# A change to a kernel

A Trainium2 kernel in Tile. Each change is traced through the code before it is run; then its result is given, and at the end why.

## The inputs

From the reference program:

~~~python
D_MODEL = 1024
BATCH = 1
SEQ = 512
DEPTH = 2
GRID_W = 64
CTX_LEN = 256
N_EVEN = (DEPTH + 1) // 2
N_ODD = DEPTH // 2
EPS = 1e-6
NEG_INF = -1e30
N_MOD = 6
ROPE_THETA = 10000.0
ROT_AXIS = 32
A_HEADS = 4
A_HD = 64
A_VD = 2 * A_HD
A_QK = A_HEADS * 2 * A_HD
A_V = A_HEADS * A_VD
Q_BLOCK = 128
B_HEADS = 4
B_DK = 128
B_DV = 128
B_W = B_HEADS * B_DV
B_CONV = 4
B_CHUNK = 64
C_WIDTH = 512
C_BLOCKS = 8
C_BD = C_WIDTH // C_BLOCKS
C_CONV = 4
C_POW = 8.0
D_HEADS = 8
D_KV = 2
D_GROUP = D_HEADS // D_KV
D_HD = 64
WINDOW = 128
D_BLOCK = 128
FFN = 2816
FFN_CONV = 3
EVEN_SPLIT = (A_QK, A_QK, A_V, 3 * B_W, B_W, 2 * B_HEADS, 2 * B_HEADS)
EVEN_IN = sum(EVEN_SPLIT)
EVEN_OUT = A_V + B_W
ODD_SPLIT = (C_WIDTH, C_WIDTH, D_HEADS * D_HD, D_KV * D_HD, D_KV * D_HD)
ODD_IN = sum(ODD_SPLIT)
ODD_OUT = C_WIDTH + D_HEADS * D_HD
kernel_name = 'hybrid_diffusion_prefix_backbone'
~~~

The reference program's inputs, by name, type and shape:

~~~text
x: float32 [1, 512, 1024]
c: float32 [1, 1024]
ctx: float32 [1, 256, 1024]
c_ctx: float32 [1024]
w_ada: float32 [2, 1024, 6144]
b_ada: float32 [2, 6144]
norm_mix: float32 [2, 1024]
norm_ffn: float32 [2, 1024]
ffn_w_up: float32 [2, 1024, 5632]
ffn_conv: float32 [2, 3, 5632]
ffn_w_down: float32 [2, 2816, 1024]
final_norm: float32 [1024]
ev_w_in: float32 [1, 1024, 3600]
ev_w_out: float32 [1, 1024, 1024]
diff_lambda: float32 [1, 4, 64]
diff_subln: float32 [1, 128]
gdn_conv: float32 [1, 4, 1536]
gdn_a_log: float32 [1, 2, 4]
gdn_dt_bias: float32 [1, 2, 4]
gdn_norm: float32 [1, 128]
od_w_in: float32 [1, 1024, 1792]
od_w_out: float32 [1, 1024, 1024]
lru_conv: float32 [1, 4, 512]
lru_conv_b: float32 [1, 512]
lru_wa: float32 [1, 2, 8, 64, 64]
lru_ba: float32 [1, 2, 512]
lru_wx: float32 [1, 2, 8, 64, 64]
lru_bx: float32 [1, 2, 512]
lru_lambda: float32 [1, 2, 512]
swa_sink: float32 [1, 8]
~~~

## The kernel

This version passes the check below. Parts that the changes do not touch are left out, as marked.

~~~python
import math
from contextlib import ExitStack, contextmanager
import numpy as np
import concourse.bass as bass
import concourse.tile as tile
from concourse import mybir
F32 = mybir.dt.float32
F32R = mybir.dt.float32r
BF16 = mybir.dt.bfloat16
AF = mybir.ActivationFunctionType
ALU = mybir.AluOpType
AX = mybir.AxisListType
PSUM = bass.MemoryType.PSUM
DRAM = bass.MemoryType.DRAM
P = 128
D = 1024
KT = D // P
NC = 256
NL = 512
T = NC + NL
NCH = T // P
FFN = 2816
NH = FFN // P
EPS = 1e-6
NEG = -1e30
BIG = 1024
C0 = NC
L0C = 2 * NC
_SM = {}
_NSM = 0
def _reg(name, n):
    global _NSM
    _SM[name] = (_NSM, n)
    _NSM += n
# ... lines 35 to 40 left out
_CN = {}
_NCN = 0
def _regc(name, n):
    global _NCN
    _CN[name] = (_NCN, n)
    _NCN += n
# ... lines 47 to 49 left out
def _consts():
    c = np.zeros((P, _NCN), np.float32)
    def put(n, v):
        o, w = _CN[n]
        c[:, o:o + w] = v
# ... lines 55 to 68 left out
    col = np.tile(np.arange(64, dtype=np.float32), NL // 64)
# ... lines 70 to 87 left out
SEGS0 = ((NC, T), (0, NC))
SEGS1 = ((NC, NC + 256), (NC + 256, T))
HALVES = ((0, T // 2), (T // 2, T))
def _mt(w, cols):
    n = len(cols) // P
    a = np.asarray(w)[:, cols]
    k = a.shape[0] // P
    return np.ascontiguousarray(a.reshape(k, P, n, P).transpose(2, 1, 0, 3))
def _fm(v):
    v = np.asarray(v).reshape(-1, P)
    return v.T
# ... lines 99 to 103 left out
    sm = np.zeros((P, _NSM), np.float32)
    def put(n, v):
        o, w = _SM[n]
        sm[:, o:o + w] = v
# ... lines 108 to 145 left out
    rows = np.concatenate([r(512)] + [np.concatenate([r(512 + h * 64, 512 + h * 64 + 64),
                                                      r(512 + (4 + h) * 64, 512 + (4 + h) * 64 + 64)]) for h in range(4)])
# ... lines 148 to 162 left out
    def __init__(self, t):
        self.t = t
    def __getitem__(self, i):
        return self.t[i[0], i[1].start - NC:i[1].stop - NC]
class Norm:
    def __init__(self, k, xs, alloc, small=0):
        self.small = small
        self.k, self.nc, self.xs, self.alloc = k, k.nc, xs, alloc
        self.acc = alloc([P, T], F32, "acc")
        self.r = k.slot([P, T], F32, "rstd", k.sp)
    def add(self, m, seg=(0, T)):
        nc, a = self.nc, slice(*seg)
        if m == 0:
            nc.scalar.activation(self.acc[:, a], self.xs[0][:, a], AF.Square)
            return
        self.sq = self.alloc([P, T], F32, "sq")
        nc.scalar.activation(self.sq[:, a], self.xs[m][:, a], AF.Square)
        if m < KT - 1:
            nc.vector.tensor_tensor(self.acc[:, a], self.acc[:, a], self.sq[:, a], op=ALU.add)
    def finish(self, ps, seg=(0, T), sq=None):
        sq = sq or self.sq
        if self.small:
            nc, k, (a, b) = self.nc, self.k, seg
            n = (b - a) // P
            st = k.small(n, "st")
            for i in range(n):
                t = slice(a + i * P, a + i * P + P)
                nc.tensor.matmul(ps[:, i:i + 1], self.acc[:, t], k.c("ones")[:, 0:1], start=True, stop=False)
                nc.tensor.matmul(ps[:, i:i + 1], sq[:, t], k.c("ones")[:, 0:1], start=False, stop=True)
            nc.scalar.activation(st, ps[:, 0:n], AF.Sqrt, bias=k.c("eps"), scale=1.0 / D)
            nc.vector.reciprocal(st, st)
            for i in range(n):
                o = 256 + a + i * P
                nc.tensor.matmul(ps[:, o:o + P], st[:, i:i + 1].to_broadcast([P, P]), k.c("ident"), start=True, stop=True)
            nc.scalar.activation(self.r[:, a:b], ps[:, 256 + a:256 + b], AF.Copy)
        else:
            nc, (a, b) = self.nc, seg
            for i, j in ((NC, T), (0, NC)):
                i, j = max(i, a), min(j, b)
                if i < j:
                    nc.tensor.matmul(ps[:, 256 + i:256 + j], self.k.c("ones"), self.acc[:, i:j], start=True, stop=False)
                    nc.tensor.matmul(ps[:, 256 + i:256 + j], self.k.c("ones"), sq[:, i:j], start=False, stop=True)
            self.k.rstd_from(ps[:, 256 + a:256 + b], b - a, 1.0 / D, self.r[:, a:b])
        return self.r
class K:
    def __init__(self, ctx, tc, ap, out, dbg=None):
# ... lines 209 to 217 left out
        self.cp = ctx.enter_context(tc.tile_pool(name="cp", bufs=1))
        self.wr = ctx.enter_context(tc.tile_pool(name="wr", bufs=WRAW))
        self.sp = ctx.enter_context(tc.tile_pool(name="sp", bufs=SLOTS))
        self.whl = ctx.enter_context(tc.tile_pool(name="whl", bufs=WHL))
        self.cur = self.sp
        self.smt = self.cp.tile([P, _NSM], F32, name="smt")
        self.cst = self.cp.tile([P, _NCN], F32, name="cst")
        nc.sync.dma_start(self.smt, ap["sm"])
        nc.scalar.dma_start(self.cst, ap["cst"])
    def nm(self, s):
        self.n += 1
        return f"{s}_{self.n}"
    def sm(self, name, i=None, n=1):
        o, w = _SM[name]
        return self.smt[:, o:o + w] if i is None else self.smt[:, o + i:o + i + n]
    def c(self, name):
        o, w = _CN[name]
        return self.cst[:, o:o + w]
    def slot(self, shape, dt=F32, nm="s", pool=None, **kw):
        return (pool or self.cur).tile(shape, dt, tag="s", name=self.nm(nm), **kw)
    @contextmanager
    def slots(self, nm, n):
        with self.tc.tile_pool(name=nm, bufs=n, reuse_waits="tile") as p:
            old, self.cur = self.cur, p
            yield p
            self.cur = old
    def small(self, n, nm="t"):
        return self.cp.tile([P, n], F32, name=self.nm(nm))
    def big(self, nm="big", tag="big"):
        return self.pp.tile([P, BIG], F32, tag=tag, bufs=self.pcfg[tag], name=self.nm(nm))
    def sml(self, nm="sml", tag="sml"):
        return self.pp.tile([P, 512], F32, tag=tag, bufs=self.pcfg[tag], name=self.nm(nm))
    def acc(self, nm, tag="big", halves=False):
        o = P if halves else 256
        return self.big(nm, tag)[:, o:o + T]
    def gs(self, nm="gs"):
        return self.sml(nm, "gs")
    @contextmanager
    def psum(self, nm, **cfg):
        with self.tc.tile_pool(name=nm, bufs=1, space=PSUM, reuse_waits="tile") as pp:
            old = getattr(self, "pp", None), getattr(self, "pcfg", None)
            self.pp, self.pcfg = pp, cfg
            yield
            self.pp, self.pcfg = old
    @contextmanager
    def third(self):
        with self.tc.tile_pool(name=self.nm("whx"), bufs=2, reuse_waits="tile") as self.whx:
            yield
        self.whx = None
    def dump(self, name, t):
        if name in self.dbg:
            self.nc.sync.dma_start(self.dbg[name], t)
    def wload(self, src, nk, w=P):
        nc = self.nc
        raw = self.wr.tile([P, nk, w], F32, tag="raw", bufs=WRAW, name=self.nm("raw"))
        nc.sync.dma_start(raw, src)
        step = 4 * P // w if w >= P else nk
        his, los = [], []
        for a in range(0, nk, step):
            b = min(a + step, nk)
            self.nw += 1
            pool, n = (self.whx, 2) if self.whx and self.nw % 6 >= 4 else (self.whl, WHL)
            hi = pool.tile([P, b - a, w], F32R, tag="hi", bufs=n, name=self.nm("hi"))
            lo = pool.tile([P, b - a, w], F32R, tag="lo", bufs=n, name=self.nm("lo"))
            nc.scalar.activation(hi, raw[:, a:b], AF.Copy)
            eng = nc.gpsimd if self.lopool and self.nw % self.lopool == 0 else nc.vector
            eng.tensor_tensor(lo, raw[:, a:b], hi.bitcast(F32), op=ALU.subtract)
            his += [hi[:, i, :] for i in range(b - a)]
            los += [lo[:, i, :] for i in range(b - a)]
        return his, los
    def mm3(self, W, xs, segs):
        nc = self.nc
        hi, lo = W
        last = len(xs) - 1
        for n, (xh, xl) in enumerate(xs):
            for ps, a, b in segs:
                nc.tensor.matmul(ps, hi[n], xh[:, a:b], start=n == 0, stop=False)
                nc.tensor.matmul(ps, hi[n], xl[:, a:b], start=False, stop=False)
            for ps, a, b in segs:
                nc.tensor.matmul(ps, lo[n], xh[:, a:b], start=False, stop=n == last)
    def mm3_joint(self, Ws, pss, xs, segs):
        nc = self.nc
        last = len(xs) - 1
        for a, b in segs:
            for n, (xh, xl) in enumerate(xs):
                for (hi, lo), ps in zip(Ws, pss):
                    o = ps[:, a:b]
                    nc.tensor.matmul(o, hi[n], xh[:, a:b], start=n == 0, stop=False)
                    nc.tensor.matmul(o, lo[n], xh[:, a:b], start=False, stop=False)
                    nc.tensor.matmul(o, hi[n], xl[:, a:b], start=False, stop=n == last)
    def proj_joint(self, srcs, u, segs, nm="pj", tag="big"):
        Ws = [self.wload(src, KT) for src in srcs]
        pss = [self.acc(nm, tag) for _ in srcs]
        self.mm3_joint(Ws, pss, u, segs)
        return pss
    def segs(self, ps, lat=True, cx=True):
        if lat and cx:
            return [(ps[:, a:b], a, b) for a, b in HALVES]
        return [(ps[:, a:b], a, b) for a, b in (((NC, T),) if lat else ()) + (((0, NC),) if cx else ())]
    def split(self, y, w=T, pool=None, hpool=None, hp=0, **kw):
        nc = self.nc
        h = self.slot([P, T], F32R, "h", pool or hpool, **kw)
        l = self.slot([P, T], F32R, "l", pool, **kw)
        a = T - w
        if hp:
            nc.gpsimd.tensor_copy(h[:, a:T], y)
        else:
            nc.scalar.activation(h[:, a:T], y, AF.Copy)
        nc.vector.tensor_tensor(l[:, a:T], y, h[:, a:T].bitcast(F32), op=ALU.subtract)
        return h, l
    def rstd_from(self, ps_ap, w, scale, out, lnbias=None):
        nc = self.nc
        nc.scalar.activation(out, ps_ap, AF.Ln, bias=self.c("eps"), scale=scale)
        if lnbias is None:
            nc.scalar.activation(out, out, AF.Exp, scale=-0.5)
        else:
            nc.scalar.activation(out, out, AF.Exp, scale=-0.5, bias=lnbias)
        return out
    def modulate(self, xs, A, B, r, segs=SEGS0, us=None, vp=None, mp=()):
        nc = self.nc
        for a, b in segs:
            st = 0 if a >= NC else 1
            for kt in range(KT):
                h, l = us[kt][0][:, a:b], us[kt][1][:, a:b]
                if vp is None:
                    v = self.slot([P, b - a], F32, "v")
                else:
                    v = vp.tile([P, NL], F32, tag="v", name=self.nm("v"), bufs=NV)[:, 0:b - a]
                Ak, Bk = A[st][:, kt:kt + 1], B[st][:, kt:kt + 1]
                if kt in mp:
                    nc.gpsimd.tensor_tensor(v, xs[kt][:, a:b], r[:, a:b], op=ALU.mult)
                    nc.scalar.activation(v, v, AF.Identity, bias=Bk, scale=Ak)
                    nc.scalar.activation(h, v, AF.Copy)
                    nc.gpsimd.tensor_tensor(l, v, h.bitcast(F32), op=ALU.subtract)
                    continue
                nc.vector.scalar_tensor_tensor(v, xs[kt][:, a:b], Ak, r[:, a:b], op0=ALU.mult, op1=ALU.mult)
                nc.scalar.activation(h, v, AF.Identity, bias=Bk)
                nc.vector.scalar_tensor_tensor(l, v, Bk, h.bitcast(F32), op0=ALU.add, op1=ALU.subtract)
        return us
    def useg(self, pool):
        return [(self.slot([P, T], F32R, "uh", pool), self.slot([P, T], F32R, "ul", pool)) for _ in range(KT)]
    def conv(self, ps, taps, pl, y, lat_only=False, bias=None, main=None):
        nc = self.nc
        k = len(taps)
        m = pl if main is None else main
        a0 = NC if lat_only else 0
        if bias is None:
            nc.scalar.activation(y[:, a0:T], ps[:, a0:T], AF.Copy, scale=taps[m])
        else:
            nc.scalar.activation(y[:, a0:T], ps[:, a0:T], AF.Identity, scale=taps[m], bias=bias)
        regs = ((NC, T),) if lat_only else ((0, NC), (NC, T))
        for i in range(k):
# ... lines 370 to 372 left out
            for a, b in regs:
                o0, o1 = max(a, a - s), min(b, b - s)
                nc.vector.scalar_tensor_tensor(y[:, o0:o1], ps[:, o0 + s:o1 + s], taps[i], y[:, o0:o1],
                                               op0=ALU.mult, op1=ALU.add)
    def log1p_exp_neg_abs(self, x, n, nm):
        nc = self.nc
        t = self.slot([P, 4, n], F32, nm)
        e, z, z2, q = (t[:, i, :] for i in range(4))
        nc.vector.tensor_scalar(e, x, -1.0, None, op0=ALU.mult)
        nc.vector.tensor_tensor(e, e, x, op=ALU.min)
        nc.scalar.activation(e, e, AF.Exp)
        nc.vector.tensor_scalar(q, e, 2.0, None, op0=ALU.add)
        nc.vector.reciprocal(q, q)
        nc.vector.tensor_tensor(z, e, q, op=ALU.mult)
        nc.vector.tensor_tensor(z2, z, z, op=ALU.mult)
        nc.vector.tensor_scalar(q, z2, 2.0 / 15.0, 2.0 / 13.0, op0=ALU.mult, op1=ALU.add)
        for cf in (2.0 / 11.0, 2.0 / 9.0, 2.0 / 7.0, 2.0 / 5.0, 2.0 / 3.0, 2.0):
            nc.vector.tensor_tensor(q, q, z2, op=ALU.mult)
            nc.vector.tensor_scalar(q, q, cf, None, op0=ALU.add)
        nc.vector.tensor_tensor(q, q, z, op=ALU.mult)
        return q
    def softplus(self, x, n, nm):
        nc = self.nc
        q = self.log1p_exp_neg_abs(x, n, nm)
        nc.vector.scalar_tensor_tensor(q, x, 0.0, q, op0=ALU.max, op1=ALU.add)
        return q
    def ada_init(self):
        nc = self.nc
        self.sv = self.small(16, "sv")
        nc.scalar.activation(self.sv, self.sm("c"), AF.Tanh, scale=0.5)
        nc.vector.scalar_tensor_tensor(self.sv, self.sv, 1.0, self.sm("c"), op0=ALU.add, op1=ALU.mult)
        nc.vector.tensor_scalar(self.sv, self.sv, 0.5, None, op0=ALU.mult)
        nl = self.small(8, "nl")
        nc.vector.tensor_scalar(nl, self.sm("llam"), -1.0, None, op0=ALU.mult)
        sp = self.softplus(nl, 8, "spl")
        self.Aneg = self.small(8, "Aneg")
        nc.vector.tensor_scalar(self.Aneg, sp, -4.0, None, op0=ALU.mult)
        self.Apos = self.small(8, "Apos")
        nc.vector.tensor_scalar(self.Apos, sp, 4.0, None, op0=ALU.mult)
        self.hb = self.small(16, "hb")
        o0 = _SM["lba"][0]
        nc.vector.tensor_scalar(self.hb, self.smt[:, o0:o0 + 16], 0.5, None, op0=ALU.mult)
        self.mod = [[self.small(48, f"mod{l}{s}") for s in range(2)] for l in range(2)]
    def ada0(self, j, tag="sml"):
        nc = self.nc
        ps = self.sml("adaps", tag)
        for half in range(4):
            raw = self.adp.tile([P, 2, 512], F32, tag="raw", bufs=NAD, name=self.nm("adaw"))
            nc.sync.dma_start(raw, self.ap["ada0"][j][:, half * 2:half * 2 + 2, :])
            for k in range(2):
                kt = half * 2 + k
                nc.tensor.matmul(ps[0:2, :], self.sv[:, 2 * kt:2 * kt + 2], raw[:, k, :], start=kt == 0, stop=kt == KT - 1)
        rows = self.cp.tile([2, 512], F32, tag="rows", name=self.nm("rows"), bufs=1)
        nc.scalar.activation(rows, ps[0:2, :], AF.Copy)
        p2 = ps
        for f in range(4):
            nc.tensor.matmul(p2[:, 2 * f:2 * f + 2], rows[:, f * P:(f + 1) * P], self.c("ident")[0:2, 0:2], start=True, stop=True)
        v = p2[:, 0:8].rearrange("p (f s) -> p s f", s=2)
        for s in range(2):
            nc.vector.tensor_tensor(self.mod[0][s][:, 4 * j:4 * j + 4], v[:, s, :], self.sm("b_ada0", 4 * j, 4), op=ALU.add)
    def srow_init(self, pool, silu=True):
        nc = self.nc
        t = pool.tile([P, 3, D], F32, tag="srow", name=self.nm("srow"), bufs=1)
        self.srow, self.junk = t[:, 0:2, :], t[:, 2, :]
        nc.sync.dma_start(self.srow.rearrange("p s d -> p (s d)"), self.ap["crow"].to_broadcast([P, 2 * D]))
        if silu:
            nc.scalar.activation(self.srow, self.srow, AF.Silu)
        else:
            for s in range(2):
                nc.scalar.activation(self.junk, self.srow[:, s, :], AF.Tanh, scale=0.5)
                nc.vector.tensor_scalar(self.srow[:, s, :], self.srow[:, s, :], 0.5, None, op0=ALU.mult)
                nc.vector.scalar_tensor_tensor(self.srow[:, s, :], self.junk, 1.0, self.srow[:, s, :], op0=ALU.add, op1=ALU.mult)
    def ada_vec(self, src, l, j, streams, pool, raw=None):
        nc = self.nc
        raw = raw or self.wr.tile([P, D], F32, tag="raw", bufs=WRAW, name=self.nm("ada1w"))
        self.aq.dma_start(raw, src)
        junk = self.junk
        col = lambda s: self.mod[l][s][:, j:j + 1]
        if pool:
            nc.gpsimd.tensor_tensor(junk, raw, self.srow[:, 0, :], op=ALU.mult)
            nc.scalar.activation(junk, junk, AF.Copy, accum_out=col(0))
        elif streams == 2:
            nc.vector.scalar_tensor_tensor(junk, raw, 1.0, self.srow[:, 0, :], op0=ALU.mult, op1=ALU.mult, accum_out=col(0))
        if streams == 2 or not pool:
            i = streams - 1
            nc.vector.scalar_tensor_tensor(raw, raw, 1.0, self.srow[:, i, :], op0=ALU.mult, op1=ALU.mult, accum_out=col(i))
    def ada0_next(self, n):
        for _ in range(n):
            j = self.a0next
            self.ada_vec(self.ap["ada0t"][j - 16], 0, j, 2, True)
            self.a0next += 1
    def ada_bias(self, l, j0, j1, streams=2):
        for s in range(streams):
            m = self.mod[l][s][:, j0:j1]
            self.nc.vector.tensor_tensor(m, m, self.sm(f"b_ada{l}", j0, j1 - j0), op=ALU.add)
    def AB(self, l, m, g, streams=2):
        nc = self.nc
        A, B = [], []
        for s in range(streams):
            a = self.small(8, "A")
            nc.vector.scalar_tensor_tensor(a, self.mod[l][s][:, 8 * (m + 1):8 * (m + 2)], 1.0, self.sm(g), op0=ALU.add, op1=ALU.mult)
            A.append(a)
            B.append(self.mod[l][s][:, 8 * m:8 * (m + 1)])
        return A, B
    def loadx(self, pool=None, eng=None):
        xs = []
        for kt in range(KT):
            x = self.slot([P, T], F32, "x", pool)
            (eng or self.nc.sync).dma_start(x, self.ap["xT"][:, kt, :])
            xs.append(x)
        return xs
    def resid(self, xs, m, ps, segs, l, mi):
        nc = self.nc
        for a, b in segs:
            nc.vector.scalar_tensor_tensor(xs[m][:, a:b], ps[:, a:b],
                                           self.mod[l][0 if a >= NC else 1][:, 8 * mi + m:8 * mi + m + 1],
                                           xs[m][:, a:b], op0=ALU.mult, op1=ALU.add)
    def headnorm(self, os, nrm, gain, extra=None):
# ... lines 491 to 501 left out
        for i, o in enumerate(os):
            nc.vector.scalar_tensor_tensor(o, o, gain, nrm[:, i, :], op0=ALU.mult, op1=ALU.mult)
            if extra is not None:
                nc.gpsimd.tensor_tensor(o, o, extra[i], op=ALU.mult)
    def lam_prep(self):
        nc = self.nc
        s1 = self.small(1, "s1")
        s2 = self.small(1, "s2")
        jk = self.slot([P, 64], F32, "jk")
        lv = self.sm("lamv")
        nc.vector.scalar_tensor_tensor(jk, lv[:, 0:64], 1.0, lv[:, 64:128], op0=ALU.mult, op1=ALU.mult, accum_out=s1)
        nc.vector.scalar_tensor_tensor(jk, lv[:, 128:192], 1.0, lv[:, 192:256], op0=ALU.mult, op1=ALU.mult, accum_out=s2)
        nc.scalar.activation(s1, s1, AF.Exp)
        nc.scalar.activation(s2, s2, AF.Exp)
        self.nlam = self.small(1, "nlam")
        nc.vector.tensor_tensor(self.nlam, s2, s1, op=ALU.subtract)
        lam_init = 0.8 - 0.6 * math.exp(0.0)
        nc.vector.tensor_scalar(self.nlam, self.nlam, -lam_init, None, op0=ALU.add)
        self.sg = self.small(1, "sg")
        nc.vector.tensor_scalar(self.sg, self.sm("subln"), 1.0 - lam_init, None, op0=ALU.mult)
    def attn_head(self, h, qk, Vh, o, pool, ae):
        nc = self.nc
        ident = self.c("ident")
        for (t0, nt, k1) in ((2, 2, T), (4, 2, T), (0, 2, NC)):
            nkt = k1 // P
            wts = [pool.tile([P, 3, 256], F32, tag="wT", name=self.nm("wT"), bufs=NWT) for _ in range((nkt + 2) // 3)]
            for qi in range(nt):
                qt = t0 + qi
                es = []
                st = pool.tile([P, 6], F32, tag="st", name=self.nm("st"), bufs=8)
                for m in range(2):
# ... lines 533 to 540 left out
                    e = ae.tile([P, T], F32, tag="e", name=self.nm("e"), bufs=NE)
# ... lines 542 to 546 left out
                for g in range(0, nkt, 3):
                    gn = min(3, nkt - g)
                    pt = self.sml("pT")
                    for j in range(gn):
                        nc.tensor.transpose(pt[:, j * P:j * P + P], es[0][:, (g + j) * P:(g + j + 1) * P], ident)
                    nc.scalar.activation(wts[g // 3][:, 0:gn, qi * P:qi * P + P],
                                         pt[:, 0:gn * P].rearrange("p (a b) -> p a b", a=gn), AF.Copy)
            po = self.sml("pav")
            for kt in range(nkt):
                nc.tensor.matmul(po[:, 0:nt * P], Vh[:, kt * P:kt * P + P], wts[kt // 3][:, kt % 3, 0:nt * P],
                                 start=kt == 0, stop=kt == nkt - 1)
            nc.scalar.activation(o[:, t0 * P:(t0 + nt) * P], po[:, 0:nt * P], AF.Copy)
    def gdn_scalars(self, ps):
        nc = self.nc
        ab = self.slot([16, T], F32, "ab")
        nc.vector.tensor_copy(ab, ps[0:16, :])
        pt = self.gs("abT")
        for c in range(NCH):
            nc.tensor.transpose(pt[:, 16 * c:16 * c + 16], ab[:, c * P:c * P + P], self.c("ident")[0:16, 0:16])
        v = pt[:, 0:96].rearrange("p (c s m) -> p s c m", s=2, m=8)
        t = self.slot([P, 2, 48], F32, "raw")
        a, b = t[:, 0, :], t[:, 1, :]
        m = "p (c m) -> p c m"
        b3, a3 = b.rearrange(m, m=8), a.rearrange(m, m=8)
        nc.vector.tensor_scalar(b3, v[:, 0], -1.0, None, op0=ALU.mult)
        for c in range(NCH):
            nc.vector.tensor_tensor(a3[:, c], v[:, 1, c], self.sm("dtb"), op=ALU.add)
        spb = self.softplus(b, 48, "spb")
        g = self.softplus(a, 48, "spg")
        ea = self.small(8, "ea")
        nc.scalar.activation(ea, self.sm("alog"), AF.Exp)
        g3 = g.rearrange(m, m=8)
        for c in range(NCH):
            nc.vector.scalar_tensor_tensor(g3[:, c], g3[:, c], -1.0, ea, op0=ALU.mult, op1=ALU.mult)
        pg = self.gs("G")
        nc.tensor.matmul(pg[:, 0:48], self.c("trif"), g, start=True, stop=True)
        nc.tensor.matmul(pg[:, 48:96], self.c("trir"), g, start=True, stop=True)
        nc.tensor.matmul(pg[:, 96:144], self.c("ones"), g, start=True, stop=True)
        nc.tensor.matmul(pg[:, 144:192], self.c("jrev"), spb, start=True, stop=True)
        G = self.small(48, "Gt")
        G3 = G.rearrange(m, m=8)
        for d in range(2):
            nc.vector.tensor_copy(G3[:, :, 4 * d:4 * d + 4], pg[:, 48 * d:48 * d + 48].rearrange(m, m=8)[:, :, 4 * d:4 * d + 4])
        nc.vector.tensor_copy(spb.rearrange(m, m=8)[:, :, 4:8], pg[:, 144:192].rearrange(m, m=8)[:, :, 4:8])
        self.gl = self.small(48, "gl")
        nc.scalar.activation(self.gl, pg[:, 96:144], AF.Exp)
        self.kds = self.small(48, "kds")
        nc.vector.tensor_tensor(self.kds, pg[:, 96:144], G, op=ALU.subtract)
        nc.vector.tensor_tensor(self.kds, self.kds, spb, op=ALU.subtract)
        nc.scalar.activation(self.kds, self.kds, AF.Exp)
        self.neg = self.small(48, "neg")
        nc.scalar.activation(self.neg, G, AF.Exp)
        nc.vector.tensor_scalar(self.neg, self.neg, -1.0, None, op0=ALU.mult)
        self.Gb = self.small(48, "Gb")
        nc.vector.tensor_tensor(self.Gb, G, spb, op=ALU.add)
        self.nGb = self.small(48, "nGb")
        nc.vector.tensor_scalar(self.nGb, self.Gb, -1.0, None, op0=ALU.mult)
        pr = self.gs("GT")
        nc.tensor.transpose(pr[0:48, 0:P], G, self.c("ident"))
        gt = self.slot([48, P], F32, "GT")
        nc.vector.tensor_copy(gt, pr[0:48, 0:P])
        self.gdr = self.dp.tile([48, P], F32, name="gdr")
        nc.sync.dma_start(self.gdr, gt)
    def col(self, t, n):
        d, h = n // 4, n % 4
        i = 8 * self.cs[d] + 4 * d + h
        return t[:, i:i + 1]
    def grow(self, dst):
        for d in range(2):
            i = 8 * self.cs[d] + 4 * d
            self.nc.sync.dma_start(dst[:, 4 * d:4 * d + 4, :], self.gdr[i:i + 4, :].unsqueeze(0).to_broadcast([P, 4, P]))
    def chunk(self, d):
        c = self.cs[d]
        return slice(c * P, c * P + P)
    def loc(self, t, d):
        v = t[:, :, self.chunk(d)]
        return v if d == 0 else v[:, :, ::-1]
    def gdn_init(self):
        nc, gp = self.nc, self.gp
        self.S = [gp.tile([P, 4, P], F32, name=f"S{d}") for d in range(2)]
        self.XT = gp.tile([P, 8, P], F32, name="XT")
        self.X64 = gp.tile([64, 8, 64], F32, name="X64")
        nc.gpsimd.memset(self.XT.rearrange("p n t -> p (n t)"), 0.0)
        nc.gpsimd.memset(self.X64.rearrange("p n t -> p (n t)"), 0.0)
        self.LTo = gp.tile([P, 8, 32], F32, name="LTo")
        nc.gpsimd.memset(self.LTo.rearrange("p n t -> p (n t)"), 0.0)
    def gdn_prep(self, s):
        nc, gp = self.nc, self.gp
        self.cs = (s, (1, 0, 5, 4, 3, 2)[s])
        qT, kT = self.qT, self.kT
        A = gp.tile([P, 8, P], F32, tag="A", name=self.nm("A"), bufs=2)
        self.grow(A)
        kr = gp.tile([P, 4, P], F32, tag="kr", name=self.nm("kr"), bufs=2)
        nc.scalar.activation(kr, self.loc(kT, 1), AF.Copy)
        kk = lambda n: kT[:, n, self.chunk(0)] if n < 4 else kr[:, n - 4, :]
        nc.gpsimd.tensor_tensor(A, A, self.c("mbf").unsqueeze(1).to_broadcast([P, 8, P]), op=ALU.add)
        for n in range(8):
            nc.scalar.activation(A[:, n, :], A[:, n, :], AF.Exp, bias=self.col(self.nGb, n))
        LT = gp.tile([P, 8, P], F32, tag="LT", name=self.nm("LT"), bufs=2)
        fl = lambda t: t.rearrange("p h t -> p (h t)")
        for d in range(2):
            pk = self.gs("kk")
            for h in range(4):
                nc.tensor.matmul(pk[:, h * P:h * P + P], kk(4 * d + h), kk(4 * d + h), start=True, stop=True)
            nc.vector.scalar_tensor_tensor(fl(LT[:, 4 * d:4 * d + 4, :]), pk, -1.0, fl(A[:, 4 * d:4 * d + 4, :]), op0=ALU.mult, op1=ALU.mult)
        LTd = gp.tile([P, 8, 32], F32, tag="LTd", name=self.nm("LTd"), bufs=1)
        blk = lambda b: slice(32 * b, 32 * b + 32)
        for b in range(4):
            nc.scalar.activation(LTd[blk(b)], LT[blk(b), :, blk(b)], AF.Copy)
        for d in range(2):
            pq = self.gs("qk")
            ql = self.loc(qT, d)
            for h in range(4):
                nc.tensor.matmul(pq[:, h * P:h * P + P], kk(4 * d + h), ql[:, h, :], start=True, stop=True)
            Ad = A[:, 4 * d:4 * d + 4, :]
            nc.vector.tensor_tensor(fl(Ad), pq, fl(Ad), op=ALU.mult)
        self.U[s] = (self.cs, A, kr, LT)
        self.Ll[s] = LTd
    def gdn_inv(self, s):
        nc, gp = self.nc, self.gp
# ... lines 667 to 669 left out
        Ll = gp.tile([P, 1056], F32, tag="Ll", name=self.nm("Ll"), bufs=1)
# ... lines 671 to 673 left out
        Xl = gp.tile([P, 288], F32, tag="Xl", name=self.nm("Xl"), bufs=1)
        nc.gpsimd.tensor_copy(Xl[:, 0:256], self.c("xinit"))
        pr = gp.tile([P, 2, 4, 16], F32, tag="pr", name=self.nm("pr"), bufs=1)
        X = Xl.rearrange("p (s x) -> p s x", s=2)[:, :, 0:128].rearrange("p s (a j) -> p s a j", j=32)
        L = Ll.rearrange("p (s x) -> p s x", s=2)
# ... lines 679 to 683 left out
        Xd = gp.tile([P, 8, 32], F32, tag="Xd", name=self.nm("Xd"), bufs=2)
        nc.vector.transpose(Xd.rearrange("p n (a g) -> p a n g", g=4), Xl[:, 0:256].rearrange("p (a b) -> p a b", b=32))
        XTd = gp.tile([P, 8, 32], F32, tag="XTd", name=self.nm("XTd"), bufs=2)
        nc.vector.transpose(XTd, Xd)
        blk = lambda b: slice(32 * b, 32 * b + 32)
        py = self.gs("lv0")
        py3 = py[:, 0:128].rearrange("p (n i) -> p n i", i=16)
        po3 = py[:, 128:256].rearrange("p (n i) -> p n i", i=16)
        Y0 = gp.tile([P, 8, 16], F32, tag="Y0", name=self.nm("Y0"), bufs=1)
# ... lines 693 to 702 left out
    def gdn_merge(self, s):
        nc, gp = self.nc, self.gp
# ... lines 705 to 713 left out
        Y = gp.tile([P, 8, 32], F32, tag="Y", name=self.nm("Y"), bufs=1)
# ... lines 715 to 731 left out
        lo, hi = slice(0, 64), slice(64, 128)
        pc = self.gs("lv2")
        pc3 = pc.rearrange("p (n i) -> p n i", i=64)
        Y2 = gp.tile([P, 8, 64], F32, tag="Y2", name=self.nm("Y2"), bufs=1)
# ... lines 736 to 743 left out
    def gdn_step(self, s):
        nc, gp = self.nc, self.gp
        self.cs, A, kr = self.U.pop(s)[:3]
        v = gp.tile([P, 2, 512], F32, tag="v", name=self.nm("v"), bufs=1)
        first, last = s == 0, s == NCH - 1
        kT, S = self.kT, self.S
# ... lines 750 to 752 left out
        B = gp.tile([P, 8, P], F32, tag="B", name=self.nm("B"), bufs=1)
        kd = gp.tile([P, 8, P], F32, tag="kd", name=self.nm("kd"), bufs=1)
# ... lines 755 to 768 left out
                    nc.tensor.transpose(ptk[:, hs(h)], kk(4 * d + h), self.c("ident"))
# ... lines 770 to 780 left out
        for d in range(2):
# ... lines 782 to 784 left out
            vn[d] = gp.tile([P, 4, P], F32, tag="vn", name=self.nm("vn"), bufs=2)
# ... lines 786 to 809 left out
    def proj(self, src, u, lat=True, cx=True, nm="pj", tag="big", segs=None):
        W = self.wload(src, KT)
        ps = self.acc(nm, tag, segs is None and lat and cx)
        self.mm3(W, u, self.segs(ps, lat, cx) if segs is None else [(ps[:, a:b], a, b) for a, b in segs])
        return ps
    def tanh_silu2(self, y, out=None):
        nc = self.nc
        th = self.slot([P, T], F32, "th")
        nc.scalar.activation(th, y, AF.Tanh, scale=0.5)
        nc.vector.scalar_tensor_tensor(y if out is None else out, th, 1.0, y, op0=ALU.add, op1=ALU.mult)
    def gdn_proj(self, j, u, silu=True):
        nc = self.nc
        gconv = self.sm("gconv")
        ps = self.proj(self.ap["w0"][j], u)
        y = self.slot([P, T], F32, "cv")
        self.conv(ps, [gconv[:, 4 * j + i:4 * j + i + 1] for i in range(4)], 2, y)
        if silu:
            nc.scalar.activation(y, y, AF.Silu)
        else:
            self.tanh_silu2(y)
        return y
    def gdn_qk(self, j0, dst, lnb, u):
        nc = self.nc
        ys = []
        for h in range(4):
            y = self.gdn_proj(j0 + h, u)
            ys.append(y)
            sq = self.slot([P, T], F32, "lsq")
            nc.scalar.activation(sq, y, AF.Square)
            for a, b in ((NC, T), (0, NC)):
                ps = self.gs("l2")
                nc.tensor.matmul(ps[:, 0:b - a], self.c("ones"), sq[:, a:b], start=True, stop=True)
                nc.vector.tensor_copy(dst[:, h, a:b], ps[:, 0:b - a])
        f = dst.rearrange("p h t -> p (h t)")
        self.rstd_from(f, 4 * T, 1.0, f, lnbias=lnb)
        for h in range(4):
            (nc.gpsimd if h % 2 else nc.vector).tensor_tensor(dst[:, h, :], ys[h], dst[:, h, :], op=ALU.mult)
    def gdn_v(self, h, u):
        nc = self.nc
        y = self.gdn_proj(8 + h, u, False)
        for g in range(2):
            pt = self.sml("vT")
            for i in range(3):
                c = 3 * g + i
                nc.tensor.transpose(pt[:, i * P:i * P + P], y[:, c * P:c * P + P], self.c("ident"))
            if g == 0:
                o = self.slot([P, NCH, P], F32, "vst")
            nc.scalar.activation(o[:, 3 * g:3 * g + 3, :], pt[:, 0:384].rearrange("p (a b) -> p a b", a=3), AF.Copy, scale=0.5)
        nc.sync.dma_start(self.vdr[:, :, h * P:h * P + P].rearrange("c t d -> t c d"), o)
    def rope(self, q, tmp, off=NC, eng=None):
        nc = self.nc
        lat = q[:, off:off + NL]
        nc.vector.stream_shuffle(tmp, lat, mask=[i + 16 if i < 16 else i - 16 for i in range(32)])
        (eng or nc.gpsimd).tensor_tensor(tmp, tmp, self.c("sin"), op=ALU.mult)
        nc.vector.tensor_tensor(lat, lat, self.c("cos"), op=ALU.mult)
        nc.vector.tensor_tensor(lat, lat, tmp, op=ALU.add)
    def halves(self, x, st, l, moves):
        nc = self.nc
        rows = (slice(0, 64), slice(64, P))
        for i, (me, other) in enumerate((rows, rows[::-1])):
            nc.scalar.activation(st[i][me], x[me], AF.Copy)
            lo = l[i] if isinstance(l, list) else l
            HE[i](nc).tensor_tensor(lo[me], x[me], st[i][me].bitcast(F32), op=ALU.subtract)
            dst, src = moves[i]
            HQ(nc).dma_start(dst[other], src[me])
    def attn_qk(self, i, u):
        nc = self.nc
        ps = self.proj(self.ap["w0"][12 + i], u)
        l = self.slot([P, T], F32R, "aq")
        t = l.bitcast(F32)
        nc.scalar.activation(t, ps, AF.Copy, scale=0.125 if i < 4 else 1.0)
        h = self.slot([P, T], F32R, "ah")
        self.rope(t, h.bitcast(F32)[:, 0:NL])
        nc.scalar.activation(h, t, AF.Copy)
        nc.gpsimd.tensor_tensor(l, t, h.bitcast(F32), op=ALU.subtract)
        nc.sync.dma_start(self.qdr[i, 0], h.bitcast(F32))
        nc.sync.dma_start(self.qdr[i, 1], t)
    def attn_load(self, h, at):
        nc = self.nc
        up, dn = slice(0, 64), slice(64, P)
        q, k = self.qdr[h], self.qdr[4 + h]
        r = []
        for half in (up, dn):
            for src in (((q, 0), (q, 1)), ((k, 0), (k, 0)), ((k, 1), (k, 1))):
                t = at.tile([P, T], F32R, tag="qk", name=self.nm("qk"), bufs=NQK)
                for o, (d, i) in zip((up, dn), src):
                    nc.gpsimd.dma_start(t[o], d[i, half])
                r.append(t)
        return r
    def attn_v(self, h, u):
        nc = self.nc
        ps = self.proj(self.ap["w0v"][h], u)
# ... lines 902 to 904 left out
        for g in range(2):
            pt = self.sml("vT")
            for i in range(3):
                c = 3 * g + i
                nc.tensor.transpose(pt[:, i * P:i * P + P], t[:, c * P:c * P + P], self.c("ident"))
            nc.scalar.activation(vh[:, 384 * g:384 * g + 384], pt[:, 0:384], AF.Copy)
        return vh
    def ynorm(self, os, gain, at, pool, extra=None, **kw):
        nrm = at.tile([P, 2, T], F32, tag="nrm", name=self.nm("nrm"), bufs=1)
        self.headnorm(os, nrm, gain, extra)
        return [self.split(o, pool=pool, **kw) for o in os]
    def layer0_mixer(self):
        nc, tc = self.nc, self.tc
        w0 = self.ap["w0"]
        with ExitStack() as es:
            self.dp = es.enter_context(tc.tile_pool(name="dram", bufs=1, space=DRAM))
            self.vdr = self.dp.tile([NCH, P, 512], F32, name="vdr")
            self.qdr = self.dp.tile([8, 2, P, T], F32, name="qdr")
            ga = es.enter_context(tc.tile_pool(name="ga", bufs=1, reuse_waits="tile"))
            with self.psum("ps0", big=2, sml=PSML, gs=4 - PSML):
                with self.slots("p1", 20), tc.tile_pool(name="adp", bufs=NAD, reuse_waits="tile") as self.adp:
                    xs = self.loadx(eng=nc.scalar)
                    for j in ADO[0]:
                        self.ada0(j, "gs")
                    nb = Norm(self, xs, self.slot, NS[0])
                    for m in range(KT):
                        nb.add(m)
                    r = nb.finish(self.big("rms"))
                    for j in ADO[1]:
                        self.ada0(j, "gs")
                    A, B = self.AB(0, 0, "nm0")
                    u = self.modulate(xs, A, B, r, us=self.useg(self.sp), mp=MPOOL[0])
                with tc.tile_pool(name="gp", bufs=1, reuse_waits="tile") as self.gp:
                    self.qT = self.gp.tile([P, 4, T], F32, name="qT")
                    self.kT = self.gp.tile([P, 4, T], F32, name="kT")
                    self.lam_prep()
                    self.srow_init(ga, False)
                    self.a0next = 16
                    self.gdn_qk(4, self.kT, None, u)
                    psab = self.acc("ab", halves=True)
                    self.mm3(self.wload(self.ap["w0ab"], KT, 16), u, [(psab[0:16, a:b], a, b) for a, b in HALVES])
                    self.gdn_scalars(psab)
                    self.gdn_qk(0, self.qT, self.c("lnq"), u)
                    self.gdn_init()
                    self.U, self.Ll, self.seen = {}, {}, set()
                    self.gdn_prep(0)
                    self.gdn_prep(1)
# ... lines 952 to 954 left out
                    for j in range(16, 40):
                        raw = self.gp.tile([P, D], F32, tag=("v", "B", "kd")[j % 3], name=self.nm("adaw"), bufs=1)
                        self.ada_vec(self.ap["ada0t"][j - 16], 0, j, 2, True, raw)
                    self.a0next = 40
                    self.ada_bias(0, 16, 40)
                    self.O = ga.tile([P, 4, T], F32, tag="srow", name="O", bufs=1)
# ... lines 961 to 970 left out
                    V = [self.attn_v(h, u) for h in range(4)]
            with self.psum("ps1", big=3, sml=2), tc.tile_pool(name="at", bufs=1, reuse_waits="tile") as at, \
                    tc.tile_pool(name="ae", bufs=1, reuse_waits="tile") as ae:
                oa = []
                yt = lambda tag, n, pool=at: pool.tile([P, T], F32, tag=tag, name=self.nm(tag), bufs=n)
                yt2 = lambda tag: at.tile([P, 2, T], F32, tag=tag, name=self.nm(tag), bufs=1)
                hg = self.small(1, "hg")
                nc.vector.tensor_scalar(hg, self.sm("gnorm"), 0.5, None, op0=ALU.mult)
                for h in range(4):
                    qk = self.attn_load(h, at)
# ... lines 981 to 999 left out
                def out0(m, seg):
                    ps = self.proj(self.ap["w0o"][m], ya, nm="wo", segs=[seg])
                    self.resid(xs, m, ps, [seg], l=0, mi=2)
                r = self.passes(SEGS0, nb, out0, DF[0])
        return xs, r
    def passes(self, segs, nb, step, df, tag="big"):
        wait = None
        for seg in segs:
            for m in range(KT):
                step(m, seg)
                nb.add(m, seg)
                if wait and m == df:
                    nb.finish(self.big("rms", tag), *wait)
                    wait = None
# ... lines 1014 to 1018 left out
    def ffn(self, l, xs, r, lat_only):
        with self.psum(f"psf{l}", big=4), ExitStack() as self.ctx2:
            return self.ffn_body(l, xs, r, lat_only)
    def ffn_body(self, l, xs, r, lat_only):
        nc = self.nc
        A, B = self.AB(l, 3, f"nf{l}", streams=1 if lat_only else 2)
        sg = SEGS1 if lat_only else SEGS0
        vp = self.ctx2.enter_context(self.tc.tile_pool(name=f"vp{l}", bufs=1, reuse_waits="tile"))
        if lat_only:
            up = self.ctx2.enter_context(self.tc.tile_pool(name="u1", bufs=1, reuse_waits="tile"))
            us = [tuple(Lat(up.tile([P, NL], F32R, name=f"u1{i}{kt}")) for i in range(2)) for kt in range(KT)]
        else:
            us = self.useg(self.ctx2.enter_context(self.tc.tile_pool(name="u0", bufs=2 * KT, reuse_waits="tile")))
        self.cur = self.ctx2.enter_context(self.tc.tile_pool(name=f"sf{l}", bufs=SFF, reuse_waits="tile"))
# ... lines 1033 to 1037 left out
        def down(gi, hs, m, segs):
            g0, gn = starts[gi], groups[gi]
            W = self.wload(self.ap[f"wd{l}"][m][:, g0:g0 + gn, :], gn)
            ps = self.acc("dn", halves=segs is SEGS0)
            self.mm3(W, hs, [(ps[:, a:b], a, b) for a, b in (HALVES if segs is SEGS0 else segs)])
            self.resid(xs, m, ps, segs, l, 5)
        if lat_only:
            self.ctx2.enter_context(self.third())
        self.fp = self.ctx2.enter_context(self.tc.tile_pool(name=f"fp{l}", bufs=1))
# ... lines 1047 to 1049 left out
        for gi, gn in enumerate(groups):
            hs = []
            for j in range(starts[gi], starts[gi] + gn):
# ... lines 1053 to 1056 left out
                for part in range(2):
                    ps = pss[part] if j == 0 else self.proj(srcs[part], u, True, not lat_only)
                    y = self.fp.tile([P, T], F32, tag="y", name=self.nm("y"), bufs=NY)
# ... lines 1060 to 1080 left out
    def layer1_mixer(self, xs, r):
        with self.slots("sl1", SL1) as self.ul1, self.psum("psl1", pj=2, sc=1, pt=1, po=1):
            return self.layer1_body(xs, r)
    def lru(self, ct, u):
        nc, lp = self.nc, self.lp
        lw = lp.tile([P, 4, P], F32, tag="lw", name=self.nm("lw"), bufs=2)
        nc.sync.dma_start(lw, self.ap["lw"][ct])
        lc = self.sm("lconv")
        ps = self.proj(self.ap["w1"][ct], u, tag="pj")
        xc = self.slot([P, T], F32, "xc")
        self.conv(ps, [lc[:, 4 * ct + i:4 * ct + i + 1] for i in range(4)], 2, xc, bias=self.sm("lconvb", ct))
        ps = self.proj(self.ap["w1"][10 + ct], u, cx=False, tag="pj")
# ... lines 1093 to 1104 left out
        zz = self.lp.tile([P, 2, T], F32, tag="lz", name=self.nm("lz"), bufs=1)
# ... lines 1106 to 1140 left out
    def swa_block(self, i, qs, kk, V):
        nc, lp = self.nc, self.lp
        kst, kl = kk
        lo, hi = max(i - 1, 0), min(i + 2, 4)
# ... lines 1145 to 1148 left out
        rs = lp.tile([P, 2, 8], F32, tag="rs1", name=self.nm("rs1"), bufs=2)
        for kv in range(2):
            ks = slice(64 * kv, 64 * kv + 64)
            for g in range(4):
# ... lines 1153 to 1165 left out
                st = lp.tile([P, 1], F32, tag="st1", name=self.nm("st1"), bufs=8)
                nc.vector.reduce_max(st[:, 0:1], ps[:, 256:257 + nk], axis=AX.X, negate=True)
                e = lp.tile([P, 641], F32, tag="e1", name=self.nm("e1"), bufs=2)
                nc.scalar.activation(e[:, 0:nk + 1], ps[:, 256:257 + nk], AF.Exp, bias=st[:, 0:1], accum_out=rs[:, 0, 2 * g + kv:2 * g + kv + 1])
                pT = lp.tile([P, 5, P], F32, tag="pT1", name=self.nm("pT1"), bufs=NPT)
# ... lines 1171 to 1174 left out
                        nc.tensor.transpose(pt[:, j * P:j * P + P], e[:, (g0 + j) * P:(g0 + j + 1) * P], self.c("ident"))
# ... lines 1176 to 1181 left out
        ot = lp.tile([P, 8, 64], F32, tag="ot1", name=self.nm("ot1"), bufs=1)
        nc.vector.tensor_tensor(ot, po.rearrange("p (a b) -> p a b", a=8), rs[:, 1, :].unsqueeze(2).to_broadcast([P, 8, 64]), op=ALU.mult)
        pt = self.sml("oT1", "pt")
        of = ot.rearrange("p a b -> p (a b)")
        for g in range(4):
            nc.tensor.transpose(pt[:, g * P:g * P + P], of[:, g * P:g * P + P], self.c("ident"))
# ... lines 1188 to 1191 left out
    def out1(self, xs, m, k, ys, segs):
        W = self.wload(self.ap["w1o"][m][:, k:k + 4, :], 4)
        ps = self.acc("wo1", "pj")
        self.mm3(W, ys, [(ps[:, a:b], a, b) for a, b in segs])
        self.resid(xs, m, ps, segs, l=1, mi=2)
    def layer1_body(self, xs, r):
        nc, tc = self.nc, self.tc
        A, B = self.AB(1, 0, "nm1")
        self.cur = self.sp
        w1 = self.ap["w1"]
        with tc.tile_pool(name="l1", bufs=1, reuse_waits="tile") as lp:
            self.lp = lp
            self.mk = lp.tile([P, 3, P], BF16, name="mk")
# ... lines 1205 to 1207 left out
            V = self.slot([P, NCH, P], F32, "V1")
# ... lines 1209 to 1223 left out
                    nc.tensor.transpose(pt[:, i * P:i * P + P], vT[:, c * P:c * P + P], self.c("ident"))
                nc.scalar.activation(V[:, 3 * g:3 * g + 3, :], pt[:, 0:384].rearrange("p (a b) -> p a b", a=3), AF.Copy)
            qs = [lp.tile([P, 4, NL], F32R, name=f"q1{i}") for i in range(2)]
# ... lines 1227 to 1246 left out
    def run(self):
# ... lines 1248 to 1250 left out
        xs, r = self.layer0_mixer()
# ... lines 1252 to 1258 left out
        r = self.ffn(1, xs, r, True)
        self.cur = self.sp
        for a, b in SEGS1:
            for kt in range(KT):
                y = self.slot([P, 256], F32, "fo")
                if kt in FPOOL:
                    nc.gpsimd.tensor_tensor(y, xs[kt][:, a:b], r[:, a:b], op=ALU.mult)
                    nc.scalar.activation(y, y, AF.Copy, scale=self.sm("fin", kt))
                else:
                    nc.vector.scalar_tensor_tensor(y, xs[kt][:, a:b], self.sm("fin", kt), r[:, a:b], op0=ALU.mult, op1=ALU.mult)
                nc.sync.dma_start(self.out[:, kt, a - NC:b - NC], y)
SLOTS = 22
NV = 2
AD0 = 1
AD1 = 7
OH = 0
GATES = ((0, 1), (2, 3), (), ())
NQK = 8
NE = 5
NWT = 3
ADS = 2
DF = (-1, -1, 1, 2)
LO = (0, 0)
QO = (0, 1, 2, 3)
RE = (1, 1)
HE = (lambda nc: nc.vector, lambda nc: nc.vector)
HQ = lambda nc: nc.gpsimd
NAD = 6
ADO = ((), (2, 3, 0, 1))
YS = ((0, 1, 2, 3), ())
FPOOL = (2, 5, 7)
NPT = 3
NS = (0, 0, 0, 1, 1)
PSML = 1
LOPOOL = 3
SFF = 7
SL1 = 17
NY = 4
WRAW = 3
WHL = 4
MPOOL = ((2, 5), (2, 5), (2, 5), (2, 5))
def build(tc, ap, out, dbg=None):
    with ExitStack() as ctx:
        K(ctx, tc, ap, out, dbg).run()
def kernel(**inputs):
    import concourse.bacc as _bacc
    from concourse.bass_utils import run_bass_kernel_spmd as _run
    arrays = {f"in_{k}": v for k, v in pack(inputs).items()}
    nc = _bacc.Bacc("TRN2", target_bir_lowering=False, num_devices=1)
    ap = {k[3:]: nc.dram_tensor(k, v.shape, mybir.dt.from_np(v.dtype), kind="ExternalInput").ap() for k, v in arrays.items()}
    out = nc.dram_tensor("out_0_dram", (P, KT, NL), F32, kind="ExternalOutput").ap()
    with tile.TileContext(nc) as tc:
        build(tc, ap, out)
    r = _run(nc, [arrays], core_ids=[0])
    got = np.asarray(r.results[0]["out_0_dram"])
    return np.ascontiguousarray(got.transpose(2, 1, 0).reshape(1, NL, D))
~~~

## The check

Each version is built for the chip and then run in the instruction-level simulator with its race detector on. The run must end, and the outputs must be finite and agree with the reference within bounds. A version can fail by a data race, a semaphore race, a deadlock, NaN or inf, wrong values, a read of memory that it has not written, or a refusal by the build. The simulator fills memory that was never written with NaN and refuses most reads of bytes that still belong to an earlier tile. Tile gives a tile its slot at its first write; tiles of one tag take their slots in the order in which the code first writes them, while other ready work may be reordered; a deadlock over slots is found when the kernel is built. The race detector takes semaphore waits and drains, with what follows from them, as order. Queue order serves between TensorE's matmuls and transposes, except in the row-tile case below; on another engine it does not order a compute instruction's write after an earlier compute instruction's read, whatever the distance. It also counts as data races, when nothing orders them, two engines on one PSUM bank and 32-partition quadrant, reads included; two matmuls from different row tiles of one tiling mode into one bank and quadrant; and two Pool instructions in which different Q7 cores both read or both write the same 16 partitions, the cores being counted from each operand's start partition. A wait on an engine's compute instruction covers its earlier compute instructions. Most reads of SBUF or PSUM bytes last written under another tensor's name are refused, padding included.

## Change 1, to the kernel above

~~~diff
--- before.py
+++ after.py
@@ -333,11 +333,11 @@
         else:
             nc.scalar.activation(out, out, AF.Exp, scale=-0.5, bias=lnbias)
         return out
-    def modulate(self, xs, A, B, r, segs=SEGS0, us=None, vp=None, mp=()):
+    def modulate(self, xs, A, B, r, segs=SEGS0, us=None, vp=None, mp=(), kts=range(KT)):
         nc = self.nc
         for a, b in segs:
             st = 0 if a >= NC else 1
-            for kt in range(KT):
+            for kt in kts:
                 h, l = us[kt][0][:, a:b], us[kt][1][:, a:b]
                 if vp is None:
                     v = self.slot([P, b - a], F32, "v")
@@ -391,11 +391,12 @@
             nc.vector.tensor_scalar(q, q, cf, None, op0=ALU.add)
         nc.vector.tensor_tensor(q, q, z, op=ALU.mult)
         return q
-    def softplus(self, x, n, nm):
+    def softplus(self, x, n, nm, out=None):
         nc = self.nc
         q = self.log1p_exp_neg_abs(x, n, nm)
-        nc.vector.scalar_tensor_tensor(q, x, 0.0, q, op0=ALU.max, op1=ALU.add)
-        return q
+        out = q if out is None else out
+        nc.vector.scalar_tensor_tensor(out, x, 0.0, q, op0=ALU.max, op1=ALU.add)
+        return out
     def ada_init(self):
         nc = self.nc
         self.sv = self.small(16, "sv")
@@ -421,13 +422,10 @@
             nc.sync.dma_start(raw, self.ap["ada0"][j][:, half * 2:half * 2 + 2, :])
             for k in range(2):
                 kt = half * 2 + k
-                nc.tensor.matmul(ps[0:2, :], self.sv[:, 2 * kt:2 * kt + 2], raw[:, k, :], start=kt == 0, stop=kt == KT - 1)
-        rows = self.cp.tile([2, 512], F32, tag="rows", name=self.nm("rows"), bufs=1)
-        nc.scalar.activation(rows, ps[0:2, :], AF.Copy)
-        p2 = ps
-        for f in range(4):
-            nc.tensor.matmul(p2[:, 2 * f:2 * f + 2], rows[:, f * P:(f + 1) * P], self.c("ident")[0:2, 0:2], start=True, stop=True)
-        v = p2[:, 0:8].rearrange("p (f s) -> p s f", s=2)
+                for f in range(4):
+                    nc.tensor.matmul(ps[:, 2 * f:2 * f + 2], raw[:, k, f * P:f * P + P], self.sv[:, 2 * kt:2 * kt + 2],
+                                     start=kt == 0 and f == 0, stop=kt == KT - 1 and f == 3, skip_group_check=True)
+        v = ps[:, 0:8].rearrange("p (f s) -> p s f", s=2)
         for s in range(2):
             nc.vector.tensor_tensor(self.mod[0][s][:, 4 * j:4 * j + 4], v[:, s, :], self.sm("b_ada0", 4 * j, 4), op=ALU.add)
     def srow_init(self, pool, silu=True):
@@ -465,12 +463,13 @@
         for s in range(streams):
             m = self.mod[l][s][:, j0:j1]
             self.nc.vector.tensor_tensor(m, m, self.sm(f"b_ada{l}", j0, j1 - j0), op=ALU.add)
-    def AB(self, l, m, g, streams=2):
+    def AB(self, l, m, g, streams=2, part=None):
         nc = self.nc
         A, B = [], []
         for s in range(streams):
             a = self.small(8, "A")
-            nc.vector.scalar_tensor_tensor(a, self.mod[l][s][:, 8 * (m + 1):8 * (m + 2)], 1.0, self.sm(g), op0=ALU.add, op1=ALU.mult)
+            k = slice(0, 8) if part is None else slice(4 * part, 4 * part + 4)
+            nc.vector.scalar_tensor_tensor(a[:, k], self.mod[l][s][:, 8 * (m + 1):8 * (m + 2)][:, k], 1.0, self.sm(g)[:, k], op0=ALU.add, op1=ALU.mult)
             A.append(a)
             B.append(self.mod[l][s][:, 8 * m:8 * (m + 1)])
         return A, B
@@ -571,13 +570,17 @@
         nc.vector.tensor_scalar(b3, v[:, 0], -1.0, None, op0=ALU.mult)
         for c in range(NCH):
             nc.vector.tensor_tensor(a3[:, c], v[:, 1, c], self.sm("dtb"), op=ALU.add)
-        spb = self.softplus(b, 48, "spb")
-        g = self.softplus(a, 48, "spg")
+        spb = self.softplus(b, 48, "spb", self.small(48, "spbo"))
+        g = self.softplus(a, 48, "spg", self.small(48, "spgo"))
         ea = self.small(8, "ea")
         nc.scalar.activation(ea, self.sm("alog"), AF.Exp)
         g3 = g.rearrange(m, m=8)
         for c in range(NCH):
             nc.vector.scalar_tensor_tensor(g3[:, c], g3[:, c], -1.0, ea, op0=ALU.mult, op1=ALU.mult)
+        return g, spb
+    def gdn_decay(self, g, spb):
+        nc = self.nc
+        m = "p (c m) -> p c m"
         pg = self.gs("G")
         nc.tensor.matmul(pg[:, 0:48], self.c("trif"), g, start=True, stop=True)
         nc.tensor.matmul(pg[:, 48:96], self.c("trir"), g, start=True, stop=True)
@@ -932,19 +935,21 @@
                     r = nb.finish(self.big("rms"))
                     for j in ADO[1]:
                         self.ada0(j, "gs")
-                    A, B = self.AB(0, 0, "nm0")
-                    u = self.modulate(xs, A, B, r, us=self.useg(self.sp), mp=MPOOL[0])
+                    u = self.useg(self.sp)
+                    for i in range(2):
+                        self.modulate(xs, *self.AB(0, 0, "nm0", part=i), r, us=u, mp=MPOOL[0], kts=range(4 * i, 4 * i + 4))
                 with tc.tile_pool(name="gp", bufs=1, reuse_waits="tile") as self.gp:
                     self.qT = self.gp.tile([P, 4, T], F32, name="qT")
                     self.kT = self.gp.tile([P, 4, T], F32, name="kT")
                     self.lam_prep()
+                    self.gdn_qk(4, self.kT, None, u)
                     self.srow_init(ga, False)
                     self.a0next = 16
-                    self.gdn_qk(4, self.kT, None, u)
                     psab = self.acc("ab", halves=True)
                     self.mm3(self.wload(self.ap["w0ab"], KT, 16), u, [(psab[0:16, a:b], a, b) for a, b in HALVES])
-                    self.gdn_scalars(psab)
+                    dec = self.gdn_scalars(psab)
                     self.gdn_qk(0, self.qT, self.c("lnq"), u)
+                    self.gdn_decay(*dec)
                     self.gdn_init()
                     self.U, self.Ll, self.seen = {}, {}, set()
                     self.gdn_prep(0)
@@ -1284,7 +1289,7 @@
 HE = (lambda nc: nc.vector, lambda nc: nc.vector)
 HQ = lambda nc: nc.gpsimd
 NAD = 6
-ADO = ((), (2, 3, 0, 1))
+ADO = ((), (2, 0, 3, 1))
 YS = ((0, 1, 2, 3), ())
 FPOOL = (2, 5, 7)
 NPT = 3
~~~

### Trace

1. The hunks in order.
 - `modulate` gains `kts=range(KT)`.
 - `softplus` gains `out`.
 - `ada0` drops the `rows` tile and the K=2 flips; it now writes `ps[:, 2f:2f+2]` straight from `raw` as stationary, with one `start` per bank and `skip_group_check=True`.
 - `AB` gains `part` and writes `a[:, k]` only.
 - `gdn_scalars` puts both softplus results in `small(48)` tiles and returns `g, spb`; the rest becomes `gdn_decay`.
 - `layer0_mixer` calls `useg` first, then `AB` and `modulate` twice; `srow_init` goes behind `gdn_qk(4)`, and `gdn_decay` goes behind `gdn_qk(0)`.
 - `ADO` becomes `(2, 0, 3, 1)`.

2. `ada0` operand shapes. The stationary is `raw[:, k, f*P:f*P+P]`, [128,128] fp32 in SBUF. The moving operand is `self.sv[:, 2*kt:2*kt+2]`, [128,2] fp32. The output is [128,2] in a one-bank `gs` tile. Contraction is over the 128 rows of one kt, so `ps[p, 2f+s]` is the sum over kt and rows of `raw[row, f*P+p]*sv[row, s]`. The old path put the same sum in row s, column f*P+p, then flipped it into column 2f+s. The view `"p (f s) -> p s f"` still fits, and `v[:, s, :]` is [128,4], matching `mod[...][:, 4*j:4*j+4]`.

3. `ada0` accumulation flags. Does the lone `start` break the other three column groups?
 - First trip, kt=0 f=0: start is true and M=128, so all four quadrants of the bank have their bits cleared; columns 0:2 are overwritten and their bits set.
 - kt=0, f=1..3: start is false and the bits of columns 2:8 are clear, so they overwrite. Had `start` been true for each f at kt=0 only, nothing would have been pending either.
 - Middle, kt=3 f=2: bits are set, so it adds. Last, kt=7 f=3: it adds with stop.
 The Trainium skill's PSUM page gives exactly this idiom: `first_mm` on the first matmul issued there, disjoint columns for later groups. A start at a later kt would have dropped sums; none exists, since `kt == 0 and f == 0` holds once per call.

4. The idiom needs f=0 to be issued before f=1..3. All four at kt=0 read the same `raw` tile and the same `sv` columns, and f=0 is the earliest in program order and the write that gives the tile its slot. Later kt writes to a column follow earlier ones through a write-after-write dependency. Matmuls complete in program order on this engine. The sim's group check is switched off by the keyword; the vector read covers columns 0:8, all written, and depends on the last matmul of each f. No unwritten PSUM byte is read.

5. Removed block in `ada0`. It took away the ScalarE evacuation into `rows` and the second PE round. The waits lost are PE→ACT, ACT→PE and the reuse of `rows`; nothing else read `rows`. What remains is PE→DVE on the bank, then release of the `gs` tile after the two vector adds. Only VectorE reads that bank now, so no second reader meets it. Row tiles: K=128 everywhere in the call, replacing K=2.

6. `AB` and `modulate`. Part 0: k=0:4, so `a[:, 0:4]` comes from `mod` columns 8:12, which j=2 writes. Part 1: `a[:, 4:8]` from columns 12:16, written by j=3. Does a half-written `a` get read in its empty columns? With `kts=range(0,4)` the reads are `A[st][:, kt:kt+1]` for kt 0..3; with range(4,8) they are 4..7 of the second pair of tiles. Every column read was written under that same tile. B columns 0:4 are j=0's and 4:8 are j=1's. All four j precede both `AB` calls in program order. Other callers use part None, which gives k=0:8 as before.

7. `u` coverage. Trips: i=0 lat kt 0..3, ctx kt 0..3, then i=1 the same for 4..7. Each of 8 tiles gets columns 256:768 and 0:256 of h and l, so all are full. `mp` (2,5) hits kt 2 in i=0 and kt 5 in i=1. First writes of uh/ul go kt 0 to 7 as before. `useg` moving ahead of `AB` only moves `tile()` calls, and slots come at first write. The v slots come from the p1 pool and free after l, needing no later slot.

8. `srow_init` moved. It writes the `srow` tag tile in `ga`; its readers are `ada_vec` calls later. `gdn_qk`, `gdn_proj`, `conv` and `proj` as printed name neither `srow` nor `a0next`. The `O` tile of that tag still comes later. Closed.

9. `gdn_scalars` slots. `sp` has 22; u holds 16 and `rstd` 1, leaving 5. Sequence: ab, raw, spb, spg (4), then `gdn_qk(0)`: cv, lsq, cv, lsq, cv, lsq, cv, lsq, then GT. Suspicion: could held softplus results starve `gdn_qk(0)`, which needs four cv plus one lsq, exactly 5? If `spb` and `g` stayed in slots until `gdn_decay`, 17+2+5=24 would exceed 22 and deadlock. They do not: `out` is `self.small(48, ...)`, in `cp`, so the two slot tiles end at the final `scalar_tensor_tensor`, on operations earlier than any cv. `lsq` then rotates, and GT waits for a slot freed by work already ahead. No cycle.

10. `softplus` out. It reads x and q and writes the new tile, all [P,48] fp32 in SBUF. The in-place `g3` update and `spb.rearrange(...)[:, :, 4:8]` write act on these tiles through `rearrange`, which `G` already uses as a bare tile. `spb` is fully written before the `jrev` matmul.

11. `gdn_decay` names: `nc`, `m`, `pg`, `G`, `pr`, `gt` are all defined inside; `a, b, v, t` are not used after the cut. It sets `gl, kds, neg, Gb, nGb, gdr`; the first printed readers are in `gdn_prep(0)` through `col` and `grow`, after it. In `gdn_qk(0)` none is read.

12. PSUM: big 2×2 banks + sml 1 + gs 3 = 8, unchanged. `abT` frees after its vector reads; the l2 tiles rotate over 3; G and GT then take their turns, and each frees without a later gs tile. `psab` frees at the `ab` copy, so the 2 big slots still rotate in `gdn_qk(0)`.

13. `cp` space: less 2048 bytes for `rows`, plus 2×192 and two more A tiles; it shrinks even with padding.

14. Left out: parts of `layer0_mixer`, `conv`, `gdn_step` and others; none printed suggests an early reader of the moved values. Ranking: no certain fault was found. The riskiest access is the shared-bank accumulation, closed by `start=kt == 0 and f == 0` on an all-quadrant write; next is the slot count, closed by the `small` outputs. The forecast is that it passes.

Verdict before the run: it passes the check (chance of passing: 91 in 100).

### Result

The version passed the check.

## Why change 1 passed

A near version deadlocked:

~~~text
DeadlockException: Deadlock detected!
Tile Xl_310_2081 (needed by I-2082, InstTensorCopy from kernel.py::677) is waiting for a slot of tag 'Xl' of pool 'gp' (bufs=1); all of that tag's slots are held by Xl_207_1337.
Tile lsq_178_1195 (needed by I-1196, InstActivation from kernel.py::840) is waiting for a slot of tag 's' of pool 'sp' (bufs=22); all of that tag's slots are held by cv_147_958, cv_157_1034, cv_167_1110, cv_177_1186, spb_138_845, spg_139_868, uh_49_344, uh_51_346, uh_53_348, uh_55_350, uh_57_352, uh_59_354, uh_61_356, uh_63_358, ul_50_345, ul_52_347, ul_54_349, ul_56_351, ul_58_353, ul_60_355, ul_62_357, ul_64_359.
[cut]
~~~

From that version to this one:

~~~diff
--- before.py
+++ after.py
@@ -392,9 +392,10 @@
         nc.vector.tensor_tensor(q, q, z, op=ALU.mult)
         return q
-    def softplus(self, x, n, nm):
+    def softplus(self, x, n, nm, out=None):
         nc = self.nc
         q = self.log1p_exp_neg_abs(x, n, nm)
-        nc.vector.scalar_tensor_tensor(q, x, 0.0, q, op0=ALU.max, op1=ALU.add)
-        return q
+        out = q if out is None else out
+        nc.vector.scalar_tensor_tensor(out, x, 0.0, q, op0=ALU.max, op1=ALU.add)
+        return out
     def ada_init(self):
         nc = self.nc
@@ -570,6 +571,6 @@
         for c in range(NCH):
             nc.vector.tensor_tensor(a3[:, c], v[:, 1, c], self.sm("dtb"), op=ALU.add)
-        spb = self.softplus(b, 48, "spb")
-        g = self.softplus(a, 48, "spg")
+        spb = self.softplus(b, 48, "spb", self.small(48, "spbo"))
+        g = self.softplus(a, 48, "spg", self.small(48, "spgo"))
         ea = self.small(8, "ea")
         nc.scalar.activation(ea, self.sm("alog"), AF.Exp)
~~~

The risky place is the `sp` pool, tag `s`, with 22 slots. In `gdn_qk(0, ...)`, `u` holds 16, and the four `cv` tiles stay until the final multiplies, which need all four heads. One `lsq` must fit beside them: 16 + 4 + 1 = 21.

Moving `gdn_decay` behind `gdn_qk(0, ...)` keeps `g` and `spb` alive across it. The passing lines `self.softplus(b, 48, "spb", self.small(48, "spbo"))` and its twin put the results in `cp`, so the slot tiles end at the last `scalar_tensor_tensor`.

The near version returned `q` itself. Its message lists 16 `uh`/`ul`, four `cv`, `spb_138_845` and `spg_139_868`: 22 of 22, with `lsq_178_1195` waiting. Those two are released only by reads in `gdn_decay`. Its `pg` is a `gs` tile first written after the `l2` tiles, the last two of which need that `lsq`; so it cannot run ahead. That cycle rests on the stated rule that tiles of one tag are first written in code order, and on the message. The `Xl` line is likely downstream.

The `ada0` bank is kept right by `start=kt == 0 and f == 0`, the PSUM page's idiom.

The trace in hindsight. The forecast was right; step 9 decided it, naming the deadlock the near version met. Step 9 is false in "rstd 1, leaving 5": the message lists no `rstd`, so 16 of `u` leave 6. Its "17+2+5=24" should be 16 + 2 + 5 = 23, still over 22. Step 3 is false in "nothing would have been pending either": with `start` on every f at kt=0, f=1 clears the bits of columns 0:2, so kt=1 overwrites kt=0's sum there, by the PSUM page. The printed `start` avoids that. The pass settles the doubts on `ada0`, split `AB` coverage and the moved `srow_init` for the simulator only; the chip was not run. Step 14 names the left-out lines without resting on them.

To carry over. When a consumer is moved behind a block that allocates from the same slot tag, count the slots its inputs hold through that block, and check whether the consumer's own tiles come later in another tag's first-write order.
